# A change to a kernel

A Trainium2 kernel in raw Bass. Each change is traced through the code before it is run; then its result is given, and at the end why.

## The inputs

From the reference program:

~~~python
D_MODEL = 1024
BATCH = 1
SEQ = 128
DEPTH = 2
DEC_BATCH = 1
DEC_SEQ = 256
PAST_LEN = 128
GRID_W = 64
EPS = 1e-6
CONV_CH = 512
CONV_WIDTH = 31
N_Q_HEADS = 8
N_KV_HEADS = 2
Q_PER_KV = N_Q_HEADS // N_KV_HEADS
HEAD_DIM = 128
Q_BLOCK = 128
ROPE_THETA = 10000.0
ATTN_WIDTH = N_Q_HEADS * HEAD_DIM
KV_WIDTH = N_KV_HEADS * HEAD_DIM
IN0_WIDTH = 2 * CONV_CH + ATTN_WIDTH + 2 * KV_WIDTH
OUT0_WIDTH = CONV_CH + ATTN_WIDTH
SPLIT0 = [CONV_CH, 2 * CONV_CH, 2 * CONV_CH + ATTN_WIDTH, 2 * CONV_CH + ATTN_WIDTH + KV_WIDTH]
RET_HEADS = 8
RET_DK = 128
RET_DV = 256
RET_CHUNK = 128
RET_QK_WIDTH = RET_HEADS * RET_DK
RET_V_WIDTH = RET_HEADS * RET_DV
IN1_WIDTH = 2 * RET_QK_WIDTH + 3 * RET_V_WIDTH
SPLIT1 = [RET_QK_WIDTH, 2 * RET_QK_WIDTH, 2 * RET_QK_WIDTH + RET_V_WIDTH, 2 * RET_QK_WIDTH + 2 * RET_V_WIDTH]
N_GROUPS = 4
EXPERTS_PER_GROUP = 4
N_EXPERTS = N_GROUPS * EXPERTS_PER_GROUP
EXPERT_FF = 512
TOP_K = 2
~~~

The reference program's inputs, by name, type and shape:

~~~text
x_prompt: float32 [1, 128, 1024]
x_sample: float32 [1, 256, 1024]
cache_k0: float32 [1, 2, 128, 128]
cache_v0: float32 [1, 2, 128, 128]
state_ret_fwd1: float32 [1, 8, 128, 256]
state_ret_bwd1: float32 [1, 8, 128, 256]
c: float32 [1, 1024]
c_ctx: float32 [1024]
norm_mix_g0: float32 [1024]
mod_w0: float32 [1024, 6144]
mod_b0: float32 [6144]
in_w0: float32 [1024, 2560]
conv_w0: float32 [31, 512]
conv_b0: float32 [512]
conv_norm_g0: float32 [512]
conv_norm_b0: float32 [512]
q_norm_g0: float32 [128]
k_norm_g0: float32 [128]
out_w0: float32 [1536, 1024]
norm_ffn_g0: float32 [1024]
moe_grp_w0: float32 [1024, 4]
moe_grp_b0: float32 [4]
moe_rtr_w0: float32 [4, 1024, 4]
moe_rtr_b0: float32 [4, 4]
moe_w_gate0: float32 [16, 1024, 512]
moe_w_up0: float32 [16, 1024, 512]
moe_w_down0: float32 [16, 512, 1024]
norm_mix_g1: float32 [1024]
mod_w1: float32 [1024, 6144]
mod_b1: float32 [6144]
in_w1: float32 [1024, 8192]
ret_decay_fwd1: float32 [8]
ret_decay_bwd1: float32 [8]
out_w1: float32 [2048, 1024]
norm_ffn_g1: float32 [1024]
moe_grp_w1: float32 [1024, 4]
moe_grp_b1: float32 [4]
moe_rtr_w1: float32 [4, 1024, 4]
moe_rtr_b1: float32 [4, 4]
moe_w_gate1: float32 [16, 1024, 512]
moe_w_up1: float32 [16, 1024, 512]
moe_w_down1: float32 [16, 512, 1024]
final_norm_g: float32 [1024]
~~~

## The kernel

This version passes the check below. Parts that the changes do not touch are left out, as marked.

~~~python
from contextlib import ExitStack
import numpy as np
import concourse.bass as bass
from concourse import mybir
F32 = mybir.dt.float32
I32 = mybir.dt.int32
U32 = mybir.dt.uint32
ALU = mybir.AluOpType
ACT = mybir.ActivationFunctionType
AX = mybir.AxisListType.X
P = 128
D = 1024
KD = D // P
TT = 3
NT = TT * P
SLOT = 4096
NRING = 6
NSLOT = 8
LOW = 9064
CONV = 512
CB = CONV // P
TAPS = 31
PAD = TAPS // 2
MODW, MODS = 2048, 4
# ... lines 25 to 29 left out
QH, KH, HD = 8, 2, 128
HQK = QH + KH
# ... lines 32 to 38 left out
OVS = (NT - CAP) // OVC
OVG = 5
MORE = 10
DIRECT = PAIRS - 2
UROWS = 2 * OVC
# ... lines 44 to 58 stand in the diff
V_RW, V_RB, V_DEC, V_QKG = 280, 600, 640, 656
V_ALL = 912
STEP_CHUNK = {"q": 0, "k": 2, "v": 4, "f": 8, "b": 12}
def plan_retention():
# ... lines 63 to 68 left out
    e += [("A", 0, 0)] + f[0:2] + [("B", 0, 0)] + f[2:4] + [("A", 1, 0)] + f[4:6] + [("C", 0, 0)] + f[6:7]
    e += [("B", 1, 0)] + f[7:9]
    f = jobs("v2", "f2", "b2")
    e += [("A", 2, 0)] + [("C", 1, 0)] + outs(0, 0, 6) + [("B", 2, 0)] + f[0:2] + [("A", 3, 0)] + f[2:4]
# ... lines 73 to 80 left out
RET = plan_retention()
# ... lines 82 to 85 left out
def plan_taps():
    left, order, prior = {}, [], None
# ... lines 88 to 97 left out
STREAM, PLACE = [], []
# ... lines 99 to 112 left out
def plan_stream():
# ... lines 114 to 117 left out
    use = [("mod", 0, c) for c in range(MODS)] + [("in", 0, 0), ("in", 0, 1)]
# ... lines 119 to 121 left out
    first = sorted(set(use), key=use.index)
# ... lines 123 to 134 left out
    for n, (kind, layer, c) in enumerate(seen):
# ... lines 136 to 138 left out
INDEX = {key: i for i, key in enumerate(STREAM)}
USES = [sum(PLACE[j] == PLACE[i] for j in range(i)) for i in range(len(STREAM))]
BEFORE = [max([j for j in range(i) if PLACE[j] == PLACE[i]], default=None) for i in range(len(STREAM))]
JOBS = {}
for _c, _k in ((0, CB), (1, CB), (2, TT), (3, TT), (4, TT)):
    for _t in range(_k):
        JOBS[(0, _c, _t)] = len(JOBS) + 1
for _kind, _s, _t in RET:
    if _kind == "job":
# ... lines 148 to 156 stand in the diff
BACK_BANK = ((2, 3, 4, 7, 5, 6), (2, 3, 4, 7, 0, 1))
FEW_BACK = ((1, 2), (2, 6), (0, 4))
STEPS = ((5, 4, 1), (9, 4, 5))
NORM_BANKS = {1: (6, 0, 2), 3: (6, 4, 2)}
BACK_TO_H = {1: (4, 6, 0), 3: (0, 4, 6)}
def turn_bank(s, t, half):
    if s in NORM_BANKS:
        return NORM_BANKS[s][t] + half
    if s == 0:
        return FIRST_BANKS[half][t]
# ... lines 167 to 172 left out
PAIR_NO = {st: n for n, st in enumerate(STEPS1)}
# ... lines 174 to 182 left out
UNTIL = {e: n for n, e in enumerate(SHARED)}
# ... lines 184 to 189 left out
def backbone_kernel(nc, x_in, cst, par, fgain, cache_k, cache_v, st_in, mod_w, in_w, out_w, w_gate,
                    w_up, w_down, y_out, new_k, new_v, st_out):
    with ExitStack() as ctx:
        def sb(name, shape, dt=F32):
            return ctx.enter_context(nc.sbuf_tensor(name, shape, dt))[:]
        def sem(name):
            return ctx.enter_context(nc.semaphore(name))
        PS = ctx.enter_context(nc.psum_tensor("PS", [P, 8, 512], F32))
        ring = sb("ring", [P, NRING * SLOT])
        x = sb("x", [P, TT, D])
        hT = sb("hT", [P, KD, NT])
        gate_row = sb("gate_row", [P, 2, D])
        C = sb("C", [P, C_ALL])
        V = sb("V", [P, V_ALL])
        cond = sb("cond", [P, KD, 32])
        modc = sb("modc", [P, 2, 48, 2])
        gain = sb("gain", [P, 4, KD, 2])
# ... lines 207 to 216 left out
        def slot(i):
            if i < NRING:
                return ring[:, i * SLOT:(i + 1) * SLOT]
            o = LOW + (i - NRING) * SLOT
            return area[:, o:o + SLOT]
# ... lines 222 to 261 left out
        modrow, qk = a0(2, 512), a0(TT, HQK, HD)
# ... lines 263 to 296 left out
        par_loaded, x_loaded, cache_loaded = sem("par_loaded"), [sem(f"x_loaded{t}") for t in range(TT)], sem("cache_loaded")
        ring_loaded = [sem(f"ring_loaded{i}") for i in range(NSLOT + 1)]
        cond_ready, mod_mm, mod_copied, mod_col_mm, mod_ready, gain_ready = map(sem, (
            "cond_ready", "mod_mm", "mod_copied", "mod_col_mm", "mod_ready", "gain_ready"))
        sumsq, rms, xn_ready, xnT_mm, hT_dve, hT_act, x_ready = map(sem, (
            "sumsq", "rms", "xn_ready", "xnT_mm", "hT_dve", "hT_act", "x_ready"))
        diag_ready, gate_mm, gate_copied, proj_mm, out_slot, out_mm, out_add = map(sem, (
            "diag_ready", "gate_mm", "gate_copied", "proj_mm", "out_slot", "out_mm", "out_add"))
        sig_done, glu_done, qk_copied, qk_sq, qk_rms, qk_ready, qkT_mm, qkT_copied = map(sem, (
            "sig_done", "glu_done", "qk_copied", "qk_sq", "qk_rms", "qk_ready", "qkT_mm", "qkT_copied"))
        s_mm, s_max, exp_done, pr_ready, prT_mm, prT_copied, o_mm, o_copied, kv_out = map(sem, (
            "s_mm", "s_max", "exp_done", "pr_ready", "prT_mm", "prT_copied", "o_mm", "o_copied", "kv_out"))
        pad_zero, conv_pool, conv_dve, ln_mm, ln_var, ln_std, z_ready, zT_mm, aT_ready = map(sem, (
            "pad_zero", "conv_pool", "conv_dve", "ln_mm", "ln_var", "ln_std", "z_ready", "zT_mm", "aT_ready"))
        router_part, router_copied = sem("router_part"), sem("router_copied")
        router_mm, route_d, route_e, mem_ready, rank_mm, counts_ready, hback_mm, h_copied = map(sem, (
            "router_mm", "route_d", "route_e", "mem_ready", "rank_mm", "counts_ready", "hback_mm", "h_copied"))
        sel_ready, idx_mm, idx_ready, h_stored, gath_mm, gath_copied, egate_mm, eup_mm, silu_done, hid_ready = map(sem, (
            "sel_ready", "idx_mm", "idx_ready", "h_stored", "gath_mm", "gath_copied", "egate_mm", "eup_mm", "silu_done",
            "hid_ready"))
        hidT_mm, hidT_copied, down_mm, y_copied, pair_stored, rows_ready, y1_scaled = map(sem, (
# ... lines 318 to 323 stand in the diff
        prod_copied = sem("prod_copied")
        yd_filled, combined, selw_ready, selT_mm, selT_copied, y_gated, scat_mm, x_added = map(sem, (
            "yd_filled", "combined", "selw_ready", "selT_mm", "selT_copied", "y_gated", "scat_mm", "x_added"))
        g_loaded = [sem("g_loaded0"), sem("g_loaded1")]
        y1_back, y2_back = ([sem(f"y{i}_back{t}") for t in range(TT)] for i in (1, 2))
        expert_free = [sem("gate_free"), sem("up_free"), sem("down_free")]
        gate_half, up_half, down_half = map(sem, ("gate_half", "up_half", "down_half"))
        ov_pe, ov_act, ov_dve, ov_key, ov_stored = map(sem, ("ov_pe", "ov_act", "ov_dve", "ov_key", "ov_stored"))
        ov_picks = sem("ov_picks")
        dec_ready, mask_exp, mask_ready, job_copied, rope_done, turn_mm, turn_copied = map(sem, (
            "dec_ready", "mask_exp", "mask_ready", "job_copied", "rope_done", "turn_mm", "turn_copied"))
        kd_ready, rA_mm, smask_ready, st1_ready, rB_mm, yr_ready, yr_sq, yr_rms, mix_ready = map(sem, (
            "kd_ready", "rA_mm", "smask_ready", "st1_ready", "rB_mm", "yr_ready", "yr_sq", "yr_rms", "mix_ready"))
        mixT_mm, mixT_copied, stout_ready, state_out = map(sem, ("mixT_mm", "mixT_copied", "stout_ready", "state_out"))
        st_loaded = [sem("st_loaded0"), sem("st_loaded1")]
        y_ready, y_stored, fg_loaded = sem("y_ready"), sem("y_stored"), sem("fg_loaded")
        dve_chain, pool_chain = sem("dve_chain"), sem("pool_chain")
        def target(step):
            part = int(step[1])
# ... lines 343 to 345 left out
        def need(eng, s, value):
            if not isinstance(value, int) or value > 0:
                eng.wait_ge(s, value)
# ... lines 349 to 352 left out
        def arrived(eng, i):
            eng.wait_ge(ring_loaded[PLACE[i]], (32 if PLACE[i] == APART else 16) * (USES[i] + 1))
        def wslot(i):
            kind, _, c = STREAM[i]
            wide = kind == "out" or (kind == "moe" and c % 6 >= 4)
            return slot(PLACE[i]).rearrange("p (k n) -> p k n", n=MODW if kind == "mod" else D if wide else 512)
        def released(eng, i):
            kind, l, c = STREAM[i]
            if kind == "mod":
                eng.wait_ge(mod_mm, 12 * l + c + 1)
            elif kind == "in":
                eng.wait_ge(proj_mm, JOBS[(l, c, CB - 1 if l == 0 and c < 2 else TT - 1)])
# ... lines 365 to 373 left out
        def _(sp):
            def fill(i, src):
                sp.dma_start(slot(PLACE[i]), src).then_inc(ring_loaded[PLACE[i]], 16)
# ... lines 377 to 381 left out
            def kept(l, k):
                if l == 0 and k == 5:
                    sp.wait_ge(out_slot, 2)
                elif l == 0 and k > 5:
                    sp.wait_ge(o_mm, 2 * TT)
                    sp.wait_ge(kv_out, 64)
                    sp.wait_ge(conv_pool, 1)
                elif l == 1 and k == SUMS:
                    sp.wait_ge(proj_mm, LAST_JOB)
                    sp.wait_ge(sums_done, 6 * len(STEPS1) - 4)
                elif l == 1 and k == 4:
                    sp.wait_ge(mix_ready, 6)
                    sp.wait_ge(rB_mm, TT * 6)
                elif l == 1 and k == 6:
                    sp.wait_ge(rA_mm, 3 * RH)
                    sp.wait_ge(smask_ready, RH)
                    sp.wait_ge(kd_ready, RH)
                elif l == 1 and k > 4:
                    sp.wait_ge(rB_mm, TT * RH)
# ... lines 401 to 413 stand in the diff
                        src = mod_w[l][c]
                    elif kind == "in":
                        src = in_w[l][c if l == 0 else STEP_CHUNK[c[0]] + int(c[1])]
                    else:
                        src = out_w[l][c]
                    if PLACE[i] == TERMS and l == 1 and kind == "out":
                        sp.wait_ge(proj_mm, LAST_JOB)
                    fill(i, src)
                else:
                    if c == 0:
                        sp.wait_ge(x_ready, TT * (2 * l + 1))
                        for half, dst in enumerate((gate_row, G)):
                            sp.dma_start(dst.rearrange("p a b -> p (a b)"), expert(l, c)[:, half * 2 * D:(half + 1) * 2 * D]
                                         ).then_inc(ring_loaded[APART], 16)
                        continue
                    if c <= NSLOT:
                        kept(l, PLACE[i])
                    free(i)
                    fill(i, expert(l, c))
            sp.wait_ge(expert_free[2], 4 * PAIRS - 2)
            sp.dma_start(fg, fgain).then_inc(fg_loaded, 16)
            for t in range(TT):
                sp.wait_ge(y_ready, t + 1)
                sp.dma_start(y_out[t * P:(t + 1) * P, :], h[:, t, :]).then_inc(y_stored, 16)
# ... lines 438 to 445 stand in the diff
                                   C[:, C_SEL8:C_SEL8 + 8], start=True, stop=True)
                mm.then_inc(mod_col_mm, 1)
            def modulation(l, chunks):
                for c in chunks:
                    g, part = 3 * l + c // MODS, c % MODS
# ... lines 451 to 457 stand in the diff
                                           wslot(i)[:, kk, j * 512:j * 512 + 512], start=part == 0 and kk == 0,
                                           stop=part == MODS - 1 and kk == 1)
# ... lines 460 to 466 stand in the diff
                    turn_tile(s, t)
                if s:
                    pe.wait_ge(hT_dve, TT * s + 2)
                    pe.wait_ge(hT_act, TT * s + 2)
                    back_to_h(s, 0)
                    pe.wait_ge(hT_dve, TT * s + 4)
                    pe.wait_ge(hT_act, TT * s + 4)
            def turn_tile(s, t):
                pe.wait_ge(xn_ready, TT * s + t + 1)
                for half in range(2):
                    if t == 2 and s == 2:
                        pe.wait_ge(hT_dve, TT * s + 2)
# ... lines 479 to 481 left out
                    mm.then_inc(xnT_mm, 1)
            def back_to_h(s, t):
                for half in range(2):
                    for i in range(4):
                        mm = pe.transpose(PS[:, BACK_TO_H[s][t] + half, i * P:(i + 1) * P], hT[:, 4 * half + i, cols(t)], ident)
                    mm.then_inc(hback_mm, 1)
            def gate_rows(s, banks, chunks=range(2)):
                for c in chunks:
                    pe.wait_ge(diag_ready, 2 * s + c + 1)
                    for half in range(2):
# ... lines 492 to 513 stand in the diff
                if n < 3:
                    pe.wait_ge(glu_done if n else sig_done, n + 1)
                else:
                    pe.wait_ge(qk_copied, n - 2)
                project(lambda k: hT[:, k, cols(n % TT)], lambda k: wslot(i)[:, k, :], PS[:, n % 3, :]).then_inc(proj_mm, 1)
                if n == 0:
                    pe.wait_ge(sig_done, CB)
                for _, l, c in MODS_BEHIND[n]:
                    modulation(l, [c])
# ... lines 523 to 543 left out
            pe.wait_ge(glu_done, CB)
            pe.wait_ge(gate_copied, 4)
            pe.wait_ge(qkT_copied, 3 * TT)
            for u in range(TT * QH + 3):
# ... lines 548 to 563 left out
                if u >= 3:
# ... lines 565 to 570 left out
                    for i, kt in enumerate(tiles):
                        mm = pe.matmul(PS[:, 7, (w % 4) * P:(w % 4 + 1) * P],
                                       vv[:, kt, hd // QPK, :], prT[:, w % 2, i * P:(i + 1) * P],
                                       start=i == 0, stop=i == len(tiles) - 1)
                    if w % 4 == 3:
                        mm.then_inc(o_mm, 1)
# ... lines 577 to 583 stand in the diff
                for b in range(CB):
                    mm = pe.transpose(PS[:, 6 + t % 2, b * P:(b + 1) * P], cv[:, b, TOKCOL[t]:TOKCOL[t] + P], ident)
                mm.then_inc(ln_mm, 1)
            def conv_back(t):
# ... lines 588 to 590 left out
                for b in range(CB):
                    mm = pe.transpose(PS[:, (7, 6, 7)[t], b * P:(b + 1) * P], z[:, t, b * P:(b + 1) * P], ident)
                mm.then_inc(zT_mm, 1)
            def out0(n):
                i = INDEX[("out", 0, (1, 2, 0)[n])]
                arrived(pe, i)
                for t in range(TT):
                    if n == 2:
                        pe.wait_ge(aT_ready, t + 1)
                    for half in range(2):
                        for k in range(4):
                            lhs = aT[:, k, cols(t)] if n == 2 else oT[:, 4 * n + k, cols(t)]
# ... lines 603 to 859 left out
            for ev in RET:
# ... lines 861 to 864 left out
                if kind == "job" and ev not in UNTIL:
                    w, m = wslot(INDEX[("in", 1, a)]), PAIR_NO[a]
                    first, second, third = (UNTIL[("prod", a, i)] for i in range(3))
                    if b == 1:
                        bank_free(first)
                        product(first, 0, lambda k: hT[:, k, cols(1)], lambda k: w[:, k, 0:HALF])
                        product(first, 1, lambda k: hT[:, 4 + k, cols(1)], lambda k: w[:, 4 + k, 0:HALF]).then_inc(prod_mm, 1)
# ... lines 872 to 877 left out
                        product(first, 0, lambda k: hsum[:, 2, k, :], lambda k: term[:, 2, k, :]).then_inc(proj_mm, 1)
                    else:
                        pe.wait_ge(term_ready, 4 * m + 4)
                        product(second, 1, lambda k: hT[:, 4 + k, cols(2)], lambda k: term[:, 3, k, :]).then_inc(prod_mm, 1)
# ... lines 882 to 884 left out
                        mm.then_inc(proj_mm, 1)
                elif kind == "job":
                    i = INDEX[("in", 1, a)]
                    arrived(pe, i)
                    if a == "q0":
# ... lines 890 to 893 left out
                        pe.wait_ge(hT_dve, 2 * TT + 2 + b)
                        pe.wait_ge(hT_act, 2 * TT + 2 + b)
                    project(lambda k: hT[:, k, cols(b)], lambda k: wslot(i)[:, k, :], PS[:, n % 3, :]).then_inc(proj_mm, 1)
# ... lines 897 to 953 left out
                elif kind == "C":
# ... lines 955 to 959 left out
                            mm = pe.transpose(PS[:, 6 + t // 2, (t % 2 * 2 + i) * P:(t % 2 * 2 + i + 1) * P],
                                              mix[:, t, i * P:(i + 1) * P], ident)
                        if t:
                            mm.then_inc(mixT_mm, 1)
# ... lines 964 to 975 stand in the diff
            def norm_stats(s, t):
                if s and t == 0:
                    preload(ACT.Sqrt)
                if s == 0:
                    act.wait_ge(x_loaded[t], 16)
# ... lines 981 to 984 left out
                act.activation(stat[:, 4 + t:5 + t], stat[:, t:t + 1], ACT.Sqrt, bias=eps, scale=1.0 / D).then_inc(rms, 1)
            def last_stats(s):
# ... lines 987 to 990 left out
                act.activation(stat[:, 13:14], stat[:, 12:13], ACT.Identity, bias=eps, scale=1.0 / D).then_inc(half_sq, 1)
                act.wait_ge(x_ready, TT * s)
                act.activation(xn[:, 2, 512:D], x[:, 2, 512:D], ACT.Square, accum_out=stat[:, 2:3]).then_inc(sumsq, 1)
                act.wait_ge(half_sq, 2 * l + 2)
                act.wait_ge(sumsq, TT * s + 3)
                act.activation(stat[:, 6:7], stat[:, 2:3], ACT.Sqrt, bias=stat[:, 13:14], scale=1.0 / D).then_inc(rms, 1)
# ... lines 997 to 1003 stand in the diff
                                       bias=modc[:, l, shift + k, cnd(t):cnd(t) + 1], scale=gain[:, s, k, cnd(t):cnd(t) + 1])
                a.then_inc(hT_act, 1)
            def norm(s):
                for t in range(2):
                    norm_stats(s, t)
                if s == 2:
                    norm_evac(s, 0)
                if s % 2:
                    last_stats(s)
                else:
# ... lines 1014 to 1029 stand in the diff
                    act.activation(gate_row[:, i // 2, (i % 2) * 512:(i % 2) * 512 + 512],
                                   PS[:, banks[i % len(banks)], :], ACT.Copy).then_inc(gate_copied, 1)
            act.sem_inc(ov_stored, 16)
            act.wait_ge(par_loaded, 32)
# ... lines 1034 to 1048 stand in the diff
            for n in range(3 * TT):
                c, t = n // TT, n % TT
                heads = range(4 * c, 4 * c + 4) if c < 2 else range(QH, HQK)
                r = 16 + 4 * (n % 2)
                if n == 3 * TT - 1:
                    gate_copies(0, (3, 4), range(2))
                act.wait_ge(proj_mm, JOBS[(0, 2 + c, t)])
# ... lines 1056 to 1059 left out
                if c == 2:
                    act.activation(vv[:, (0, 2, 3)[t], :, :].rearrange("p a b -> p (a b)"), PS[:, n % 3, KH * HD:512], ACT.Copy)
                act.wait_ge(qk_sq, n + 1)
                act.activation(stat[:, r:r + len(heads)], stat[:, r + 8:r + 8 + len(heads)], ACT.Sqrt, bias=eps,
                               scale=1.0 / HD).then_inc(qk_rms, 1)
                act.wait_ge(qk_inv, n + 1)
                for i, hd in enumerate(heads):
                    a = act.activation(qk[:, t, hd, :], PS[:, n % 3, i * HD:(i + 1) * HD], ACT.Copy,
                                       scale=stat[:, r + i:r + i + 1])
# ... lines 1069 to 1091 left out
            for u in range(TT * QH + 3):
                if u < TT * QH:
# ... lines 1094 to 1096 left out
                    act.activation(pr[:, u % 3, 0:n], PS[:, 3 + u % 2, 0:n], ACT.Exp, bias=stat[:, 46 + u % 2:47 + u % 2],
                                   scale=HD ** -0.5, accum_out=stat[:, 48 + u % 2:49 + u % 2]).then_inc(exp_done, 1)
                    if u % 3 == 0:
                        mod_copies(1, [MODS + u // 3])
                if 2 <= u < TT * QH + 2:
# ... lines 1102 to 1104 left out
                    act.activation(prT[:, w % 2, 0:n], PS[:, 5 + w % 2, 0:n], ACT.Copy).then_inc(prT_copied, 1)
                if u >= 3 and (u - 3) % 4 == 3:
                    g = (u - 3) // 4
                    act.wait_ge(o_mm, g + 1)
                    act.activation(oT[:, 4 * (g % 2):4 * (g % 2) + 4, cols(g // 2)],
                                   PS[:, 7, :].rearrange("p (a b) -> p a b", a=4),
                                   ACT.Copy).then_inc(o_copied, 1)
            for t in range(TT):
                act.wait_ge(ln_var, t + 1)
                act.activation(stat[:, 58 + t % 2:59 + t % 2], stat[:, 57:58], ACT.Sqrt, bias=eps).then_inc(ln_std, 1)
            act.wait_ge(rest_loaded, 32)
            for t in range(TT):
                act.wait_ge(zT_mm, t + 1)
                for b in range(CB):
                    a = act.activation(aT[:, b, cols(t)], PS[:, (7, 6, 7)[t], b * P:(b + 1) * P], ACT.Silu,
                                       bias=V[:, V_CNB + b:V_CNB + b + 1], scale=V[:, V_CNG + b:V_CNG + b + 1])
                a.then_inc(aT_ready, 1)
            def experts(l):
# ... lines 1123 to 1125 left out
                act.activation(parts.rearrange("p a b -> p (a b)"), PS[:, 3, 0:NT], ACT.Copy).then_inc(router_copied, 1)
                for i in range(6):
                    act.wait_ge(hback_mm, 6 * l + i + 1)
                    act.activation(h[:, i // 2, (i % 2) * 512:(i % 2) * 512 + 512], PS[:, BACK_TO_H[s][i // 2] + i % 2, :],
                                   ACT.Copy).then_inc(h_copied, 1)
# ... lines 1131 to 1139 left out
                def gathered(p, half):
                    act.wait_ge(gath_mm, 2 * (base + p) + half + 1)
                    act.activation(gT[:, 4 * half:4 * half + 4, :].rearrange("p a b -> p (a b)"), PS[:, 2 + half, :],
                                   ACT.Copy).then_inc(gath_copied, 1)
                def store(src, at, landed):
                    act.dma_start(yd[bass.ds(at, P), :], src).then_inc(landed, 16)
                def unit(p, a, b, at, stored, n, bound):
                    act.wait_ge(ov_pe, a + 1)
                    act.activation(gT_few.rearrange("p a b -> p (a b)"), PS[:, 2, :], ACT.Copy).then_inc(ov_act, 1)
# ... lines 1149 to 1158 left out
                    act.activation(hidT[:, 0:2, :].rearrange("p a b -> p (a b)"), PS[:, 4, 0:HALF], ACT.Copy).then_inc(ov_act, 1)
                    if p < DIRECT:
                        act.wait_ge(ov_pe, a + 5)
                        act.wait_ge(ov_stored, stored)
                        act.activation(y_ov[:, 0:512], PS[:, 5, :], ACT.Copy).then_inc(ov_act, 1)
# ... lines 1164 to 1170 left out
                def scale_back(t):
                    act.wait_ge(y1_back[t], 16 * (l + 1))
                    act.activation(y1[l][t], y1[l][t], ACT.Identity, scale=there[:, 0, t:t + 1]).then_inc(y1_scaled, 1)
                def pair(p):
# ... lines 1175 to 1197 left out
                    if direct:
                        act.wait_ge(selT_mm, d + 1)
                        act.activation(selT.rearrange("p a b -> p (a b)"), PS[:, 7, 0:NT], ACT.Copy).then_inc(selT_copied, 1)
                    act.wait_ge(hidT_mm, g + 1)
                    act.activation(hidT.rearrange("p a b -> p (a b)"), PS[:, 4, :], ACT.Copy).then_inc(hidT_copied, 1)
# ... lines 1203 to 1211 left out
                    else:
                        need(act, pair_stored, 16 * (DIRECT * l + p))
                        for half in range(2):
                            act.wait_ge(down_mm, 2 * g + half + 1)
                            act.activation(ysb[:, half * 512:half * 512 + 512], PS[:, 5 + half, :],
                                           ACT.Copy).then_inc(y_copied, 1)
# ... lines 1218 to 1261 left out
            def copy_products(a):
                n, part = PAIR_NO[a], int(a[1])
# ... lines 1264 to 1273 left out
                act.activation(products, PS[:, UNTIL[("prod", a, 0)] % 3, :], ACT.Copy).then_inc(prod_copied, 1)
                act.wait_ge(proj_mm, JOBS[(1, a, 1)])
                act.activation(target(a)[:, 1024 + HALF:1536], PS[:, UNTIL[("prod", a, 0)] % 3, 0:HALF],
                               ACT.Copy).then_inc(prod_copied, 1)
            load_state(0)
            load_state(1)
            act.activation(dec[:, 4, :], V[:, V_DEC:V_DEC + 16], ACT.Exp).then_inc(dec_ready, 1)
            act.wait_ge(dec_ready, 2)
            lgam = dec[:, 4, :]
            for d in range(2):
                for h0, pc in ((0, (0, 1)[d]), (1, (2, 3)[d])):
                    act.activation(dec[:, h0, d * RH:(d + 1) * RH], lgam[:, d * RH:(d + 1) * RH], ACT.Exp,
                                   scale=C[:, C_POS + pc:C_POS + pc + 1])
            act.activation(dec[:, 2, :], lgam, ACT.Exp, scale=float(P)).then_inc(dec_ready, 1)
# ... lines 1288 to 1293 left out
            for ev in RET:
# ... lines 1295 to 1301 left out
                elif kind == "job" and ev in COPY_NO:
                    act.wait_ge(proj_mm, JOBS[(1, a, b)])
                    bank, part = UNTIL[ev] % 3, int(a[1])
# ... lines 1305 to 1318 left out
                    act.activation(dst[:, b, :], PS[:, bank, :],
                                   ACT.Silu if a[0] in "fb" else ACT.Copy).then_inc(job_copied, 1)
                elif kind == "gate":
                    gate_copies(2, [3, 4, 5, 6])
                elif kind == "turn":
                    for t in range(TT):
                        for j, dst in enumerate((q1T, k1T)):
                            act.wait_ge(turn_mm, 6 * a + 2 * t + j + 1)
                            act.activation(dst[:, :, cols(t)], PS[:, 3 + j, :].rearrange("p (a b) -> p a b", a=4),
                                           ACT.Copy, scale=DK ** -0.5 if j else 1.0).then_inc(turn_copied, 1)
                elif kind == "A":
                    act.wait_ge(rA_mm, 3 * a + 2)
                    need(act, state_out, 32 * a)
                    act.activation(stout.rearrange("p a b -> p (a b)"), PS[:, 4, :], ACT.Copy).then_inc(stout_ready, 1)
# ... lines 1333 to 1335 left out
                elif kind == "B":
# ... lines 1337 to 1346 left out
                    act.activation(stat[:, 24:30], stat[:, 16:22], ACT.Sqrt, bias=eps, scale=1.0 / DV).then_inc(yr_rms, 1)
                elif kind == "C":
# ... lines 1349 to 1357 left out
                    act.activation(mixT[:, o:o + 2, cols(2)], PS[:, 7, 0:2 * P].rearrange("p (a b) -> p a b", a=2),
                                   ACT.Copy).then_inc(mixT_copied, 1)
# ... lines 1360 to 1368 left out
        def _(pool):
            pool.memset(cond, 0.0).then_inc(cond_ready, 1)
            pool.memset(apad, 0.0).then_inc(pad_zero, 1)
            pool.wait_ge(rest_loaded, 32)
            pool.wait_ge(glu_done, CB)
# ... lines 1374 to 1405 left out
            for i in range(MORE):
                pool.dma_start(yd[(DIRECT + i) * P:(DIRECT + i + 1) * P, :], C[:, 0:D]).then_inc(yd_filled, 16)
# ... lines 1408 to 1414 left out
            for a in range(RH):
# ... lines 1416 to 1419 left out
                for i, (t, d) in enumerate(((0, 0), (0, 1), (1, 0), (2, 1))):
# ... lines 1421 to 1426 left out
        def _(dve):
            links = [0]
            def mark(ins):
                links[0] += 1
                ins.then_inc(dve_chain, 1)
# ... lines 1432 to 1446 stand in the diff
                                                 V[:, V_NG + 8 * s:V_NG + 8 * s + 8].unsqueeze(2).to_broadcast([P, KD, 2]),
# ... lines 1448 to 1454 stand in the diff
                if s == 4 and t == 0:
                    dve.wait_ge(fg_loaded, 16)
                if s < 4:
                    dve.tensor_scalar(xn[:, t, :], x[:, t, :], stat[:, 8 + t:9 + t], None, ALU.mult).then_inc(xn_ready, 1)
# ... lines 1459 to 1461 left out
            def norm(s, ahead=0):
                l, shift = s // 2, 24 * (s % 2)
                def evac(t):
                    dve.wait_ge(xnT_mm, 2 * (TT * s + t) + 1)
                    for k in range(4):
                        i = dve.tensor_scalar(hT[:, k, cols(t)], PS[:, turn_bank(s, t, 0), k * P:(k + 1) * P],
                                              gain[:, s, k, cnd(t):cnd(t) + 1], modc[:, l, shift + k, cnd(t):cnd(t) + 1],
                                              ALU.mult, ALU.add)
                    i.then_inc(hT_dve, 1)
                for t in range(ahead, 2):
                    scaled(s, t)
                evac(0)
                scaled(s, 2)
# ... lines 1475 to 1490 stand in the diff
                    dve.tensor_tensor(diags[s][:, c, :, :], ident.unsqueeze(1).to_broadcast([P, KD, P]),
                                      modc[:, l, piece:piece + KD, c].unsqueeze(2).to_broadcast([P, KD, P]),
                                      ALU.mult).then_inc(diag_ready, 1)
            def rope(a, b, src, heads, cos, sin):
                sin = sin.rearrange("p (x y j) -> p x y j", x=2, y=2)
                dve.tensor_tensor(a, src, cos.unsqueeze(1).to_broadcast([P, heads, P]), ALU.mult)
                for x in range(2):
                    s4 = src[:, :, 64 * x:64 * x + 64].rearrange("p h (y j) -> p h y j", y=2)
                    b4 = b[:, :, 64 * x:64 * x + 64].rearrange("p h (y j) -> p h y j", y=2)
                    for y in range(2):
                        i = dve.tensor_tensor(b4[:, :, y, :], s4[:, :, 1 - y, :],
                                              sin[:, x, y, :].unsqueeze(1).to_broadcast([P, heads, 32]), ALU.mult)
# ... lines 1503 to 1538 left out
            for b in range(CB):
                dve.wait_ge(sig_done, b + 1)
                dve.wait_ge(proj_mm, JOBS[(0, 0, b)])
# ... lines 1542 to 1596 left out
            for i in range(6):
# ... lines 1598 to 1601 left out
                part = tm[:, o:o + 512]
# ... lines 1603 to 1612 left out
            def experts(l):
# ... lines 1614 to 1643 left out
                dve.tensor_tensor(mem.rearrange("p t (g e) -> p t g e", g=NG), oh.unsqueeze(3).to_broadcast(t44),
                                  o1.unsqueeze(2).to_broadcast(t44), ALU.mult).then_inc(mem_ready, 1)
# ... lines 1646 to 1855 left out
            dve.wait_ge(hT_dve, 2 * TT + 4)
            dve.wait_ge(hT_act, 2 * TT + 4)
# ... lines 1858 to 1869 left out
            def roped(ev):
# ... lines 1871 to 1873 left out
                rope(rtmp[:, 0, :].rearrange("p (a b) -> p a b", a=4), rtmp[:, 1, :].rearrange("p (a b) -> p a b", a=4),
                     src, 4, C[:, C_COS + P * (b - 1):C_COS + P * b],
                     C[:, C_SIN + P * (b - 1):C_SIN + P * b]).then_inc(rope_done, 1)
            def pair_sums(a, b):
                m = PAIR_NO[a]
                if b == 0:
# ... lines 1880 to 1882 left out
                    if m:
                        dve.wait_ge(proj_mm, JOBS[(1, STEPS1[m - 1], 2)])
# ... lines 1885 to 1905 left out
                dve.wait_ge(proj_mm, JOBS[(1, a, 2)])
# ... lines 1907 to 1913 left out
            order = list(RET)
# ... lines 1915 to 1995 left out
def shape_constants():
# ... lines 1997 to 2004 left out
    c[:, C_MF:C_MF + P] = i[None, :] >= i[:, None]
    c[:, C_MB:C_MB + P] = i[:, None] >= i[None, :]
# ... lines 2007 to 2011 left out
    for t in range(2):
        for a in range(2):
            for y in range(2):
                o = P * t + 64 * a + 32 * y
                c[:, C_COS + o:C_COS + o + 32] = cos[a, t * P:(t + 1) * P]
                c[:, C_SIN + o:C_SIN + o + 32] = sin[a, t * P:(t + 1) * P] * (-1 if y == 0 else 1)
# ... lines 2018 to 2023 stand in the diff
    c[:, C_POS + 2] = P - 1 - i
    c[:, C_POS + 3] = i
    c[:, C_EPS] = EPS
    for t in range(TT):
        c[:, C_TOK + t] = t * P + i
    c[:, C_E64:C_E64 + NE] = np.arange(NE) * CAP - 1
    c[:, C_DESC:C_DESC + 4] = np.arange(4, 0, -1)
    c[:, C_EARLIER:C_EARLIER + 16] = np.tril(np.ones((4, 4)), -1).reshape(-1)
    c[:, C_STEP:C_STEP + OVS] = CAP + np.arange(OVS) * OVC
    c[:, C_LAND:C_LAND + 2 * OVS] = OVC
    c[:, C_LAND] = CAP
    c[:, C_TRI:C_TRI + PAIRS * PAIRS] = np.tril(np.ones((PAIRS, PAIRS)), -1).reshape(-1)
    return c
def kernel(**inputs):
# ... lines 2038 to 2042 left out
    def chunks(v):
        return v.reshape(-1, P).T
    rows = [chunks(a["mod_b0"]), chunks(a["mod_b1"])]
# ... lines 2046 to 2057 left out
    def given(name, v):
        arrays[name] = _np.ascontiguousarray(v)
        return nc.dram_tensor(name, v.shape, _mybir.dt.from_np(v.dtype), kind="ExternalInput").ap()
    def made(name, shape):
        return nc.dram_tensor(name, shape, _mybir.dt.from_np(_np.dtype("float32")), kind="ExternalOutput").ap()
    xs = _np.concatenate([a["x_prompt"][0], a["x_sample"][0]])
    args = [given("x_in", xs), given("cst", shape_constants()), given("par", _np.concatenate(rows, axis=1)),
            given("fgain", _np.broadcast_to(a["final_norm_g"], (P, D))),
            given("cache_k", a["cache_k0"][0]), given("cache_v", a["cache_v0"][0]),
            [given("st_f", a["state_ret_fwd1"][0]), given("st_b", a["state_ret_bwd1"][0])]]
    def slots(w, rows, columns):
        r, n = w.shape[0] // rows, w.shape[1] // columns
        w = w.reshape(r, rows // P, P, n, columns).transpose(3, 0, 2, 1, 4)
        return w.reshape(n * r, P, rows // P * columns)
# ... lines 2072 to 2078 stand in the diff
    args += [made("y_out", (NT, D)), made("new_k", (KH, P, HD)), made("new_v", (KH, P, HD)),
             [made("new_st_f", (RH, DK, DV)), made("new_st_b", (RH, DK, DV))]]
    backbone_kernel(nc, *args)
    r = _run(nc, [arrays], core_ids=[0]).results[0]
    y = r["y_out"]
    return (y[None, 0:P], y[None, P:NT], r["new_k"][None], r["new_v"][None], r["new_st_f"][None], r["new_st_b"][None])
~~~

## The check

Each version is built for the chip and then run in the instruction-level simulator with its race detector on. The run must end, and the outputs must be finite and agree with the reference within bounds. A version can fail by a data race, a semaphore race, a deadlock, NaN or inf, wrong values, a read of memory that it has not written, or a refusal by the build. The simulator fills memory that was never written with NaN and refuses most reads of bytes that still belong to an earlier tile. The race detector takes semaphore waits and drains, with what follows from them, as order. Queue order serves between TensorE's matmuls and transposes, except in the row-tile case below; on another engine it does not order a compute instruction's write after an earlier compute instruction's read, whatever the distance. It also counts as data races, when nothing orders them, two engines on one PSUM bank and 32-partition quadrant, reads included; two matmuls from different row tiles of one tiling mode into one bank and quadrant; and two Pool instructions in which different Q7 cores both read or both write the same 16 partitions, the cores being counted from each operand's start partition. A wait on an engine's compute instruction covers its earlier compute instructions. Most reads of SBUF or PSUM bytes last written under another tensor's name are refused, padding included.

## Change 1, to the kernel above

~~~diff
--- before.py
+++ after.py
@@ -44,15 +44,15 @@
 YROWS = (DIRECT + MORE) * P
 EPS = 1e-6
 BIG = 1e30
-C_ID, C_SEL8, C_EPS = 0, 128, 136
-C_EARLY = 138
-C_ONE, C_IOTA, C_UPPER = 138, 266, 330
-C_DF, C_DB, C_MF, C_MB = 458, 586, 714, 842
-C_COS, C_SIN = 970, 1226
-C_POS, C_SEL20 = 1482, 1486
-C_TOK, C_E64, C_STEP, C_LAND, C_TRI = 1506, 1509, 1525, 1535, 1555
-C_DESC, C_EARLIER = 1619, 1623
-C_ALL = 1639
+C_ID, C_SEL8, C_EPS, C_SEL4 = 0, 128, 136, 138
+C_EARLY = 142
+C_ONE, C_IOTA, C_UPPER = 142, 270, 334
+C_DF, C_DB, C_MF, C_MB = 462, 590, 718, 846
+C_COS, C_SIN = 974, 1230
+C_POS, C_SEL20 = 1486, 1490
+C_TOK, C_E64, C_STEP, C_LAND, C_TRI = 1510, 1513, 1529, 1539, 1559
+C_DESC, C_EARLIER = 1623, 1627
+C_ALL = 1643
 V_MODB, V_NG, V_COND = 0, 96, 128
 V_EARLY = 144
 V_CB, V_CNG, V_CNB, V_CW = 144, 148, 152, 156
@@ -148,9 +148,10 @@
         JOBS[(1, _s, _t)] = len(JOBS) + 1
 JOBS0 = 2 * CB + 3 * TT
 MOD_COLS = (5, 0)
+FIRST_MOD, FIRST_COLS = 6, 0
 def mod_bank(g):
     return 6 + g % 2 if g < 4 else 1 + g % 2
-FIRST_BANKS = ((4, 0, 1), (7, 2, 3))
+FIRST_BANKS = ((1, 2, 3), (7, 4, 5))
 GLU_BANK = ((6, 1, 2, 3), (0, 4, 5, 7))
 SECOND_BANKS = ((5, 6), (3, 4), (7, 5))
 BACK = ((0, 0), (1, 0), (0, 1), (2, 0), (1, 1), (2, 1))
@@ -318,6 +319,7 @@
             "hidT_mm", "hidT_copied", "down_mm", "y_copied", "pair_stored", "rows_ready", "y1_scaled"))
         early_ready = sem("early_ready")
         rest_loaded = sem("rest_loaded")
+        in_half = sem("in_half")
         half_ready, half_sq = sem("half_ready"), sem("half_sq")
         qk_inv = sem("qk_inv")
         hsum_ready, term_ready, prod_mm, sums_done = map(sem, ("hsum_ready", "term_ready", "prod_mm", "sums_done"))
@@ -401,13 +403,16 @@
                     sp.wait_ge(yr_sq, RH)
             sp.dma_start(V[:, 0:V_EARLY], par[:, 0:V_EARLY]).then_inc(par_loaded, 16)
             sp.dma_start(C[:, 0:C_EARLY], cst[:, 0:C_EARLY]).then_inc(par_loaded, 16)
+            for t in range(TT):
+                sp.dma_start(x[:, t, :], x_in[t * P:(t + 1) * P, :]).then_inc(x_loaded[t], 16)
             for i, (kind, l, c) in enumerate(STREAM):
-                if i == MODS + 1:
+                if i == 2:
+                    sp.dma_start(slot(PLACE[MODS])[:, 0:SLOT // 2], in_w[0][0][:, 0:SLOT // 2]).then_inc(in_half, 16)
+                if i == MODS:
+                    sp.dma_start(slot(PLACE[i])[:, SLOT // 2:], in_w[0][0][:, SLOT // 2:]).then_inc(ring_loaded[PLACE[i]], 16)
                     sp.dma_start(V[:, V_EARLY:], par[:, V_EARLY:]).then_inc(rest_loaded, 16)
                     sp.dma_start(C[:, C_EARLY:], cst[:, C_EARLY:]).then_inc(rest_loaded, 16)
-                if i == 2:
-                    for t in range(TT):
-                        sp.dma_start(x[:, t, :], x_in[t * P:(t + 1) * P, :]).then_inc(x_loaded[t], 16)
+                    continue
                 if kind != "moe":
                     free(i)
                     if kind == "mod":
@@ -438,8 +443,27 @@
             sp.wait_ge(y_stored, 16 * TT)
         @block.tensor
         def _(pe):
+            def first_modulation(h, part):
+                i = INDEX[("mod", 0, 2 * h + part)]
+                arrived(pe, i)
+                if h and part == 0:
+                    pe.wait_ge(mod_copied, 1)
+                w = slot(PLACE[i]).rearrange("p (k b n) -> p k b n", k=4, b=2)
+                for kk in range(4):
+                    for b in range(2):
+                        j = 2 * b + kk % 2
+                        mm = pe.matmul(PS[32 * j:32 * j + 32, FIRST_MOD, :], cond[:, 4 * part + kk, :], w[:, kk, b, :],
+                                       start=part == 0 and kk < 2, stop=part == 1 and kk >= 2)
+                mm.then_inc(mod_mm, 1)
+            def first_columns(h):
+                pe.wait_ge(mod_copied, h + 1)
+                for i in range(4):
+                    o = 16 * h + 4 * i
+                    mm = pe.matmul(PS[:, FIRST_COLS, o:o + 4], modrow[:, 1 - h, i * P:(i + 1) * P],
+                                   C[:, C_SEL4:C_SEL4 + 4], start=True, stop=True)
+                mm.then_inc(mod_col_mm, 1)
             def columns(l, g):
-                pe.wait_ge(mod_copied, g + 1)
+                pe.wait_ge(mod_copied, g + 2)
                 for i in range(4):
                     o = ((g % 3) * 4 + i) * 8
                     mm = pe.matmul(PS[:, MOD_COLS[l], o:o + 8], modrow[:, g % 2, i * P:(i + 1) * P],
@@ -451,7 +475,7 @@
                     i = INDEX[("mod", l, c)]
                     arrived(pe, i)
                     if part == 0:
-                        need(pe, mod_copied, g - 1)
+                        need(pe, mod_copied, g if g > 1 else 0)
                     for kk in range(2):
                         for j in range(4):
                             mm = pe.matmul(PS[32 * j:32 * j + 32, mod_bank(g), :], cond[:, 2 * part + kk, :],
@@ -460,7 +484,7 @@
                     mm.then_inc(mod_mm, 1)
                     if part == 0 and c and (l, c) != (0, MODS):
                         columns(l, g - 1)
-                if (l, chunks[-1]) in ((1, 11), (0, MODS - 1)):
+                if (l, chunks[-1]) == (1, 11):
                     columns(l, g)
             def norm_turn(s):
                 for t in range(TT):
@@ -492,22 +516,37 @@
                         pe.matmul(PS[:, banks[2 * c + half], :], ones,
                                   diags[s][:, c, 4 * half:4 * half + 4, :].rearrange("p a b -> p (a b)"),
                                   start=True, stop=True).then_inc(gate_mm, 1)
-            def project(lhs, rhs, out, order=range(KD), first=False):
-                for n, k in enumerate(order):
-                    if first:
-                        pe.wait_ge(hT_dve if k < 4 else hT_act, k % 4 + 1)
-                    mm = pe.matmul(out, lhs(k), rhs(k), start=n == 0, stop=n == KD - 1)
+            def project(lhs, rhs, out, ks=range(KD)):
+                for k in ks:
+                    mm = pe.matmul(out, lhs(k), rhs(k), start=k == 0, stop=k == KD - 1)
                 return mm
+            def glu_part(c, b, ks=range(KD)):
+                i = INDEX[("in", 0, c)]
+                return project(lambda k: wslot(i)[:, k, b * P:(b + 1) * P], lambda k: hT[:, k, :], PS[:, GLU_BANK[c][b], 0:NT], ks)
             pe.wait_ge(cond_ready, 2)
-            modulation(0, range(2))
+            first_modulation(0, 0)
             norm_turn(0)
-            modulation(0, range(2, MODS))
-            for c in range(2):
-                i = INDEX[("in", 0, c)]
-                arrived(pe, i)
-                for b in range(CB):
-                    project(lambda k: wslot(i)[:, k, b * P:(b + 1) * P], lambda k: hT[:, k, :], PS[:, GLU_BANK[c][b], 0:NT],
-                            (0, 4, 1, 5, 2, 6, 3, 7), c == 0 and b == 0).then_inc(proj_mm, 1)
+            first_modulation(0, 1)
+            first_columns(0)
+            pe.wait_ge(in_half, 16)
+            pe.wait_ge(hT_dve, 2)
+            pe.wait_ge(hT_act, 2)
+            for b in (1, 2):
+                glu_part(0, b, range(4))
+            first_modulation(1, 0)
+            first_modulation(1, 1)
+            glu_part(0, 3, range(2))
+            first_columns(1)
+            glu_part(0, 3, range(2, 4))
+            glu_part(0, 0, range(4))
+            arrived(pe, INDEX[("in", 0, 0)])
+            pe.wait_ge(hT_dve, 4)
+            pe.wait_ge(hT_act, 4)
+            for b in range(CB):
+                glu_part(0, b, range(4, KD)).then_inc(proj_mm, 1)
+            arrived(pe, INDEX[("in", 0, 1)])
+            for b in range(CB):
+                glu_part(1, b).then_inc(proj_mm, 1)
             for n in range(3 * TT):
                 i = INDEX[("in", 0, 2 + n // TT)]
                 arrived(pe, i)
@@ -577,7 +616,7 @@
             pe.wait_ge(conv_dve, 1)
             pe.wait_ge(conv_pool, 1)
             pe.wait_ge(o_copied, 2 * TT)
-            pe.wait_ge(mod_ready, 4)
+            pe.wait_ge(mod_ready, 5)
             def conv_tokens(t):
                 if t == 2:
                     pe.wait_ge(z_ready, 1)
@@ -964,12 +1003,15 @@
             experts(1)
         @block.scalar
         def _(act):
+            def first_copy(h):
+                act.wait_ge(mod_mm, 2 * h + 2)
+                act.activation(modrow[:, 1 - h, :], PS[:, FIRST_MOD, :], ACT.Copy).then_inc(mod_copied, 1)
             def mod_copies(l, chunks):
                 for c in chunks:
                     if c % MODS == MODS - 1:
                         g = 3 * l + c // MODS
                         act.wait_ge(mod_mm, 12 * l + c + 1)
-                        need(act, mod_col_mm, g - 1)
+                        act.wait_ge(mod_col_mm, g)
                         act.activation(modrow[:, g % 2, :], PS[:, mod_bank(g), :], ACT.Copy).then_inc(mod_copied, 1)
             def preload(func):
                 act.activation(stat[:, 62:63], eps, func)
@@ -997,7 +1039,7 @@
             def norm_evac(s, t):
                 l, shift = s // 2, 24 * (s % 2)
                 act.wait_ge(xnT_mm, 2 * (TT * s + t) + 2)
-                act.wait_ge(gain_ready, (1, 2, 3, 3)[s])
+                act.wait_ge(gain_ready, (2, 3, 4, 4)[s])
                 for i in range(4):
                     k = 4 + i
                     a = act.activation(hT[:, k, cols(t)], PS[:, turn_bank(s, t, 1), i * P:(i + 1) * P], ACT.Identity,
@@ -1014,16 +1056,16 @@
                     norm_stats(s, 2)
                 for t in range(s == 2, TT):
                     norm_evac(s, t)
-            def first_evac():
-                b = FIRST_BANKS[1]
+            def first_evac(h):
+                b = FIRST_BANKS[h]
                 act.wait_ge(xnT_mm, 2 * TT)
-                act.wait_ge(gain_ready, 1)
+                act.wait_ge(gain_ready, h + 1)
                 for i in range(4):
-                    k, c = 4 + i, slice(i * P, (i + 1) * P)
-                    act.activation(hT[:, k, 0:P], PS[:, b[0], c], ACT.Identity, bias=modc[:, 0, k, 0:1],
-                                   scale=gain[:, 0, k, 0:1])
-                    act.activation(hT[:, k, P:NT].rearrange("p (a b) -> p a b", a=2), PS[:, b[1]:b[2] + 1, c],
-                                   ACT.Identity, bias=modc[:, 0, k, 1:2], scale=gain[:, 0, k, 1:2]).then_inc(hT_act, 1)
+                    k = 4 * h + i
+                    a = act.activation(hT[:, k, 0:P], PS[:, b[0], i * P:(i + 1) * P], ACT.Identity, bias=modc[:, 0, k, 0:1],
+                                       scale=gain[:, 0, k, 0:1])
+                    if i % 2:
+                        a.then_inc(hT_act, 1)
             def gate_copies(s, banks, rows=range(4)):
                 for i in rows:
                     act.wait_ge(gate_mm, 4 * s + i + 1)
@@ -1034,15 +1076,14 @@
             act.wait_ge(cond_ready, 1)
             act.activation(cond[:, :, 0:2], V[:, V_COND:V_COND + 16].rearrange("p (k c) -> p k c", c=2),
                            ACT.Silu).then_inc(cond_ready, 1)
-            mod_copies(0, range(1))
             for i in range(KH):
                 act.dma_start(kc[:, i, :], cache_k[i]).then_inc(cache_loaded, 16)
                 act.dma_start(vv[:, 1, i, :], cache_v[i]).then_inc(cache_loaded, 16)
-            mod_copies(0, range(1, 2))
             for t in range(TT):
                 norm_stats(0, t)
-            mod_copies(0, range(2, 4))
-            first_evac()
+            for part in range(2):
+                first_copy(part)
+                first_evac(part)
             for b in range(CB):
                 act.wait_ge(proj_mm, JOBS[(0, 1, b)])
                 act.activation(sig[:, b, :], PS[:, GLU_BANK[1][b], 0:NT], ACT.Sigmoid).then_inc(sig_done, 1)
@@ -1432,15 +1473,28 @@
                 return links[0]
             def link(ins):
                 dve.wait_ge(dve_chain, mark(ins))
+            def first_columns(h):
+                def blocks(v, names):
+                    return v.rearrange(f"p (b h i) {names} -> p h b i {names}", b=2, h=2)[:, h]
+                dve.wait_ge(mod_col_mm, h + 1)
+                dve.tensor_tensor(blocks(modc[:, 0, 0:16, :], "c"),
+                                  PS[:, FIRST_COLS, 16 * h:16 * h + 16].rearrange("p (i b c) -> p b i c", i=4, b=2),
+                                  blocks(V[:, V_MODB:V_MODB + 16], "").unsqueeze(3).to_broadcast([P, 2, 4, 2]),
+                                  ALU.add).then_inc(mod_ready, 1)
+                dve.wait_ge(mod_ready, h + 1)
+                dve.scalar_tensor_tensor(gain[:, 0, 4 * h:4 * h + 4, :], modc[:, 0, KD + 4 * h:KD + 4 * h + 4, :], 1.0,
+                                         V[:, V_NG + 4 * h:V_NG + 4 * h + 4].unsqueeze(2).to_broadcast([P, 4, 2]),
+                                         ALU.add, ALU.mult).then_inc(gain_ready, 1)
+                dve.wait_ge(gain_ready, h + 1)
             def mod_columns(l, n, a, b, sites):
-                dve.wait_ge(mod_col_mm, (1, 2, 3, 6)[n])
+                dve.wait_ge(mod_col_mm, (2, 3, 4, 7)[n])
                 for g in range(a // 2, b // 2):
                     i = dve.tensor_tensor(modc[:, l, 16 * g:16 * g + 16, :].rearrange("p (j i) c -> p j i c", j=4),
                                           PS[:, MOD_COLS[l], 32 * g:32 * g + 32].rearrange("p (i j c) -> p j i c", i=4, j=4),
                                           V[:, V_MODB + 48 * l + 16 * g:V_MODB + 48 * l + 16 * g + 16].rearrange(
                                               "p (j i) -> p j i", j=4).unsqueeze(3).to_broadcast([P, 4, 4, 2]), ALU.add)
                 i.then_inc(mod_ready, 1)
-                dve.wait_ge(mod_ready, n + 1)
+                dve.wait_ge(mod_ready, n + 2)
                 for s in sites:
                     scale = KD * (1 + 3 * (s % 2))
                     j = dve.scalar_tensor_tensor(gain[:, s, :, :], modc[:, l, scale:scale + KD, :], 1.0,
@@ -1448,7 +1502,7 @@
                                                  ALU.add, ALU.mult)
                 if sites:
                     j.then_inc(gain_ready, 1)
-                    dve.wait_ge(gain_ready, n + (n == 0))
+                    dve.wait_ge(gain_ready, n + 1)
             def scaled(s, t):
                 dve.wait_ge(rms, TT * s + t + 1)
                 link(dve.reciprocal(stat[:, 8 + t:9 + t], stat[:, 4 + t:5 + t]))
@@ -1475,16 +1529,19 @@
                 evac(1)
                 evac(2)
             def first_norm():
-                b = FIRST_BANKS[0]
                 for t in range(TT):
                     scaled(0, t)
-                mod_columns(0, 0, 0, 2, [0])
-                dve.wait_ge(xnT_mm, 2 * TT - 1)
-                for k in range(4):
-                    c = slice(k * P, (k + 1) * P)
-                    dve.tensor_scalar(hT[:, k, 0:P], PS[:, b[0], c], gain[:, 0, k, 0:1], modc[:, 0, k, 0:1], ALU.mult, ALU.add)
-                    dve.tensor_scalar(hT[:, k, P:NT].rearrange("p (a b) -> p a b", a=2), PS[:, b[1]:b[2] + 1, c],
-                                      gain[:, 0, k, 1:2], modc[:, 0, k, 1:2], ALU.mult, ALU.add).then_inc(hT_dve, 1)
+                for part in range(2):
+                    b = FIRST_BANKS[part]
+                    first_columns(part)
+                    dve.wait_ge(xnT_mm, 2 * TT)
+                    for i in range(4):
+                        k = 4 * part + i
+                        j = dve.tensor_scalar(hT[:, k, P:NT].rearrange("p (a b) -> p a b", a=2),
+                                              PS[:, b[1]:b[2] + 1, i * P:(i + 1) * P],
+                                              gain[:, 0, k, 1:2], modc[:, 0, k, 1:2], ALU.mult, ALU.add)
+                        if i % 2:
+                            j.then_inc(hT_dve, 1)
             def gate_diag(s, chunks=range(2)):
                 l, piece = s // 2, 16 + 24 * (s % 2)
                 for c in chunks:
@@ -2018,6 +2075,8 @@
     for j in range(4):
         c[32 * j, C_SEL8 + 2 * j] = 1
         c[32 * j + 1, C_SEL8 + 2 * j + 1] = 1
+        c[32 * j, C_SEL4 + j // 2 * 2] = 1
+        c[32 * j + 1, C_SEL4 + j // 2 * 2 + 1] = 1
         c[32 * j:32 * j + 20, C_SEL20:C_SEL20 + 20] = np.eye(20)
     c[:, C_POS] = i + 1
     c[:, C_POS + 1] = P - i
@@ -2072,7 +2131,13 @@
     def pair_halves(w, k, columns):
         w = w.reshape(PAIRS, 2, 2, k, P, columns).transpose(0, 2, 4, 1, 3, 5)
         return w.reshape(2 * PAIRS, P, 2 * k * columns)
-    for n, rows, columns in (("mod_w", 256, 2048), ("in_w", D, 512), ("out_w", 512, D)):
+    def first_modulation(w):
+        w = w[:, 0:2 * D].reshape(2, 4, P, 2, 2, 512).transpose(4, 0, 2, 1, 3, 5)
+        return w.reshape(MODS, P, 4 * D)
+    mods = [slots(a[f"mod_w{l}"], 256, 2048) for l in range(2)]
+    mods[0] = _np.concatenate([first_modulation(a["mod_w0"]), mods[0][MODS:]])
+    args.append([given(f"mod_w{l}", mods[l]) for l in range(2)])
+    for n, rows, columns in (("in_w", D, 512), ("out_w", 512, D)):
         args.append([given(f"{n}{l}", slots(a[f"{n}{l}"], rows, columns)) for l in range(2)])
     for n, rows, columns in (("moe_w_gate", D, FF), ("moe_w_up", D, FF), ("moe_w_down", FF, D)):
         args.append([given(f"{n}{l}", pair_halves(a[f"{n}{l}"], rows // (2 * P), columns)) for l in range(2)])
~~~

### Trace

1. The diff, in order.
 - Constants: new `C_SEL4` at 138, `C_EARLY` 142, everything later +4.
 - `FIRST_MOD` 6, `FIRST_COLS` 0, `FIRST_BANKS` ((1,2,3),(7,4,5)).
 - New semaphore `in_half`.
 - SP: `x` loads move first; chunk ("in",0,0) is loaded as two halves.
 - PE: `first_modulation`, `first_columns`; shifted `mod_copied` counts; `project` with `ks`; split GLU projection; `mod_ready` 5.
 - ACT: `first_copy`, `first_evac(h)`, shifted `mod_col_mm` and `gain_ready`.
 - DVE: `first_columns`, shifted counts, new `first_norm`.
 - Host: SEL4 values and re-laid-out first four chunks of mod_w0.

2. Constants. 142+128=270, +64=334, +128=462, 590, 718, 846, 974, +256=1230, 1486, 1490, 1510, 1513, 1529, 1539, 1559, +64=1623, 1627, +16=1643. No overlap; growth is 16 bytes a partition. SEL4 sits in the early load, `C[:, 0:C_EARLY]`. Does PE know it has landed? ACT waits `par_loaded` 32, the sum of both early DMAs, before the second `cond_ready`, and PE waits `cond_ready` 2. Closed.

3. Weight layout. `reshape(2, 4, P, 2, 2, 512).transpose(4, 0, 2, 1, 3, 5)` gives h, part, p, kk, b, n, so chunk 2h+part holds rows (4·part+kk)·128+p and columns 1024b+512h+n. PE reads it as `"p (k b n)"` against `cond[:, 4 * part + kk, :]`. This matches. `mods[0][MODS:]` drops exactly old column group 0, since slots order is column group times 4 plus row block. Total stays 12 chunks.

4. `first_modulation`. j = 2b + kk%2: kk=0 writes quadrants 0 and 2, kk=1 writes 1 and 3, and kk=2,3 repeat. With part 0, kk<2 each quadrant gets one start; each quadrant then accumulates kk=2, and part 1's pair. Could one start clear another's bits? The Trainium skill's PSUM page gives the zero region as bank × written quadrants, and M is 32, so the four are apart. K is 128 throughout, so no row tiles differ. SEL4 sums j=0,1 into columns 0,1 and j=2,3 into 2,3: shift and scale. Right.

5. `mod_mm` reaches 4 after four calls, as `released` wants c+1; `first_copy(h)` waits 2h+2. Is bank 6 overwritten under ACT? `first_modulation(1, 0)` waits `mod_copied` 1. `glu_part(0, 0)` uses GLU_BANK[0][0]=6, but it comes after `first_columns(1)`, which waits `mod_copied` 2. Closed.

6. modrow rows: h=0 writes row 1, h=1 row 0. Group 1 rewrites row 1 after `mod_col_mm` 1; group 2 rewrites row 0 after 2; group 3 waits 3, meaning columns of group 1 done. PE: `columns(l, g)` waits g+2, group 1 being the third copy. Modulation g=2 returns to bank 6 after `mod_copied` 2; g=3 to bank 7 after 3. The removed `(0, MODS - 1)` call was columns of group 0, now replaced by `first_columns`; `(l, c) != (0, MODS)` still prevents a repeat. Consistent.

7. Turn banks. Half 0 uses 1,2,3 and half 1 uses 7,4,5; bank 6 holds modulation, bank 0 columns. ACT reads t=0 (banks 1, 7), DVE reads t=1,2 as `b[1]:b[2] + 1` (2:4, then 4:6). Does any bank see two engines? PE writes banks 1,2,3 for GLU only after `hT_dve` 2 and `hT_act` 2. Those counts come from i=1 and i=3 of part 0, so all of half 0's reads are done. Banks 4,5,7 are rewritten by `glu_part(1, b)` after both counts reach 4. Closed.

8. Bank 0. DVE reads columns 0:16 for h=0, then PE's `first_columns(1)` writes 16:32. DVE's read precedes its own `hT_dve` 2, which PE has waited for. DVE's second read precedes `hT_dve` 4, before GLU_BANK[1][0]=0 is written. No conflict.

9. hT. First GLU parts read k 0..3, written by ACT for columns 0:128 and DVE for 128:384 with two increments each. k 4..7 come after the waits for 4. In `project`, start is k==0 and stop k==7; bank 3 gets range(2), then 2..3, then 4..7, in order with no other start in that bank. `proj_mm` is incremented for b=0..3 in order, as JOBS numbers it. Totals of 4 for both hT counts are as before, so later thresholds hold.

10. The split load. Half a slot is 2048 elements, k 0..3, guarded by `in_half` 16. The other half gives `ring_loaded[PLACE[i]]` its 16, which `arrived` takes with USES 0. `continue` drops `free(i)`: is the slot already in use? The placement lines are left out; the first uses are four mod chunks and then ("in",0,0), with eight slots. The use list printed puts ("in",0,0) at index 4, consistent with the code. Nothing printed makes it a reused slot.

11. DVE `first_columns`. `"p (b h i) c"` places index 8b+4h+i, so shift is 4h+i and scale 8+4h+i. The PSUM view `(i b c) -> p b i c` matches PE's offset 16h+4i+2b+c. V is [P,2,4,1] broadcast to [P,2,4,2]. Three free dimensions each, as in `mod_columns`; one PSUM input. gain reads modc after `mod_ready` h+1, and hT evacuation follows `gain_ready` h+1. The waiting on its own semaphores answers the Trainium skill's warning that DRAIN does not make a same-engine read-after-write safe. Writing h=1 entries while ACT reads h=0 entries touches other bytes.

12. Shifted counts. `mod_ready`: 2 from the first part, then n+2, reaching 5. `gain_ready`: two, then n=2 gives 3 and n=3 gives 4; (2,3,4,4) agrees. `mod_col_mm` (2,3,4,7) agrees with one extra increment.

13. Cycle check. ACT runs three `norm_stats`, needing only x; DVE scales; PE turns, then part 1, then columns after `first_copy(0)`; DVE makes gain; ACT and DVE evacuate; PE resumes to `first_modulation(1)`; ACT copies. Nothing waits backwards. `x` loads have no earlier reader or writer.

14. The riskiest new access is the reuse of bank 6 by modulation and then GLU, closed by `pe.wait_ge(mod_copied, h + 1)`; bank 0 is closed by `pe.wait_ge(hT_dve, 2)` and, before GLU writes it, `pe.wait_ge(hT_dve, 4)`. The remaining doubt is slot placement and waits in the omitted lines. The forecast is that it passes.

Verdict before the run: it passes the check (chance of passing: 87 in 100).

### Result

The version passed the check. It also gave the right result on a Trainium2 chip.

## Why change 1 passed

A near version failed with a data race:

~~~text
PsumBankConflict: PSUM bank conflict (core 0): DVE READ(PS) and the earlier Activation READ(PS) both use PSUM bank 1, partitions 0-31, and nothing orders them: the earlier instruction is Activation instruction #15 and engine DVE is only synchronized with Activation instructions through #12.
Prior Instruction I-7333 : ACT Activation out=[dt.float32@hT_set+1152:[[3072, 128], [1, 128]]] in=[dt.float32@PS_set+896:[[4096, 128], [1, 128]], dt.float32@modc_set+6:[[192, 128], [1, 1]], dt.float32@gain_set+6:[[64, 128], [1, 1]], 0] func=ActivationFunctionType.Identity 
[cut]
~~~

From that version to this one:

~~~diff
--- before.py
+++ after.py
@@ -1061,10 +1061,10 @@
                 act.wait_ge(xnT_mm, 2 * TT)
                 act.wait_ge(gain_ready, h + 1)
-                for i in (2, 3):
-                    k, c = 4 * h + i, slice(i * P, (i + 1) * P)
-                    act.activation(hT[:, k, 0:P], PS[:, b[0], c], ACT.Identity, bias=modc[:, 0, k, 0:1],
-                                   scale=gain[:, 0, k, 0:1])
-                    act.activation(hT[:, k, P:NT].rearrange("p (a b) -> p a b", a=2), PS[:, b[1]:b[2] + 1, c],
-                                   ACT.Identity, bias=modc[:, 0, k, 1:2], scale=gain[:, 0, k, 1:2]).then_inc(hT_act, 1)
+                for i in range(4):
+                    k = 4 * h + i
+                    a = act.activation(hT[:, k, 0:P], PS[:, b[0], i * P:(i + 1) * P], ACT.Identity, bias=modc[:, 0, k, 0:1],
+                                       scale=gain[:, 0, k, 0:1])
+                    if i % 2:
+                        a.then_inc(hT_act, 1)
             def gate_copies(s, banks, rows=range(4)):
                 for i in rows:
@@ -1536,9 +1536,11 @@
                     first_columns(part)
                     dve.wait_ge(xnT_mm, 2 * TT)
-                    for i in range(2):
-                        k, c = 4 * part + i, slice(i * P, (i + 1) * P)
-                        dve.tensor_scalar(hT[:, k, 0:P], PS[:, b[0], c], gain[:, 0, k, 0:1], modc[:, 0, k, 0:1], ALU.mult, ALU.add)
-                        dve.tensor_scalar(hT[:, k, P:NT].rearrange("p (a b) -> p a b", a=2), PS[:, b[1]:b[2] + 1, c],
-                                          gain[:, 0, k, 1:2], modc[:, 0, k, 1:2], ALU.mult, ALU.add).then_inc(hT_dve, 1)
+                    for i in range(4):
+                        k = 4 * part + i
+                        j = dve.tensor_scalar(hT[:, k, P:NT].rearrange("p (a b) -> p a b", a=2),
+                                              PS[:, b[1]:b[2] + 1, i * P:(i + 1) * P],
+                                              gain[:, 0, k, 1:2], modc[:, 0, k, 1:2], ALU.mult, ALU.add)
+                        if i % 2:
+                            j.then_inc(hT_dve, 1)
             def gate_diag(s, chunks=range(2)):
                 l, piece = s // 2, 16 + 24 * (s % 2)
~~~

The place where the near version broke is the evacuation of the turned tiles, where ACT and DVE both read PSUM at the same time. The check counts two engines on one bank and 32-partition quadrant as a data race when nothing orders them, reads included, and the Trainium skill's PSUM page says the same pairing collides on the chip.

Here the work is split by bank. ACT's `first_evac(h)` reads only `PS[:, b[0], i * P:(i + 1) * P]`, which is bank 1 and then bank 7. DVE reads only `PS[:, b[1]:b[2] + 1, i * P:(i + 1) * P]`, which is banks 2 and 3, then 4 and 5. No order between the two engines is needed.

The near version split by column block instead: ACT took `for i in (2, 3)` and DVE `for i in range(2)`, each reading `b[0]` and `b[1]:b[2] + 1`. Their columns were disjoint, but the banks were shared. Its message names DVE and Activation reads of bank 1, partitions 0-31, with "nothing orders them". The printed ACT instruction writes 128 columns of hT, the form of the `hT[:, k, 0:P]` line.

PE's later writes to those banks wait for both engines: `pe.wait_ge(hT_dve, 2)` with `pe.wait_ge(hT_act, 2)`, then both at 4.

The trace in hindsight. The forecast was right. Step 7 decided it: it gave ACT banks 1 and 7 and DVE 2:4 and 4:6, and asked whether any bank sees two engines. It spelled out only PE's reuse, but the disjoint bank lists answer the ACT and DVE pair that failed in the near version.

Recounted and holding: the constants up to 1643, two `hT_act` and two `hT_dve` increments per part, `mod_ready` up to 5, `gain_ready` (2,3,4,4). Step 4 has one slip: after its start, only quadrants 0 and 2 accumulate kk=2, while quadrants 1 and 3 accumulate kk=3; its count of one start per quadrant and its conclusion hold. 

Step 10 rested on left-out placement lines for the dropped `free(i)`; the pass settles that doubt and the one in step 14. Step 14 ranked bank 6's reuse as riskiest, while the near version broke at the two-engine evacuation.

To carry over. When two engines share the evacuation of PSUM tiles, list the banks each reads at the same stage: disjoint columns of one bank still conflict, even read against read, unless the engines are ordered or in different quadrants.
